# A change to a kernel

A Trainium2 kernel in Tile. Each change is traced through the code before it is run; then its result is given, and at the end why.

## The inputs

From the reference program:

~~~python
D_MODEL = 1024
BATCH = 1
SEQ = 512
DEPTH = 1
CTX_LEN = 256
GRID_W = 64
M_HEADS = 4
M_WIDTH = D_MODEL
M_HEAD_DIM = M_WIDTH // M_HEADS
CHUNK = 64
H_WIDTH = D_MODEL
HY_ORDER = 2
HY_EMB = 33
HY_BANDS = (HY_EMB - 1) // 2
HY_FILTER_WIDTH = 64
DECAY_TARGET = 1e-2
FAST_DECAY_PCT = 0.3
SLOW_DECAY_PCT = 1.5
SHORT_CONV = 3
D_FF = ((8 * D_MODEL + 3 * 256 - 1) // (3 * 256)) * 256
EPS = 1e-6
NEG = -1e30
K_OFF = 0
V_OFF = M_WIDTH
G_OFF = 2 * M_WIDTH
Q_OFF = G_OFF + 4 * M_HEADS
O_OFF = Q_OFF + M_WIDTH
HY_OFF = O_OFF + M_WIDTH
MG_OFF = HY_OFF + 3 * H_WIDTH
N_IN = MG_OFF + 2 * D_MODEL
R_O = O_OFF - Q_OFF
R_HY = HY_OFF - Q_OFF
R_GM = MG_OFF - Q_OFF
R_GH = R_GM + D_MODEL
kernel_name = "hybrid_mlstm_hyena_diffusion_block"
~~~

The reference program's inputs, by name, type and shape:

~~~text
x: float32 [1, 512, 1024]
c: float32 [1, 1024]
ctx: float32 [1, 256, 1024]
c_ctx: float32 [1024]
w_ada: float32 [1, 1024, 6144]
b_ada: float32 [1, 6144]
norm1_g: float32 [1, 1024]
w_in: float32 [1, 1024, 9232]
b_in: float32 [1, 9232]
kq_conv_w: float32 [1, 3, 2048]
kq_conv_b: float32 [1, 2048]
m_norm_g: float32 [1, 1024]
hy_conv_w: float32 [1, 3, 3072]
hy_conv_b: float32 [1, 3072]
hy_w1: float32 [1, 33, 64]
hy_b1: float32 [1, 64]
hy_w2: float32 [1, 64, 64]
hy_b2: float32 [1, 64]
hy_w3: float32 [1, 64, 64]
hy_b3: float32 [1, 64]
hy_w4: float32 [1, 64, 4096]
hy_freq: float32 [1, 64]
hy_decay: float32 [1, 2, 2, 1024]
hy_skip: float32 [1, 2, 1024]
w_pm: float32 [1, 1024, 1024]
w_ph: float32 [1, 1024, 1024]
w_out: float32 [1, 1024, 1024]
norm2_g: float32 [1, 1024]
ffn_w1: float32 [1, 1024, 2816]
ffn_w3: float32 [1, 1024, 2816]
ffn_w2: float32 [1, 2816, 1024]
final_g: float32 [1024]
~~~

## The kernel

This version passes the check below. Parts that the changes do not touch are left out, as marked.

~~~python
import math
import numpy as np
import concourse.bass as bass
import concourse.tile as tile
from concourse import mybir
F32 = mybir.dt.float32
F32R = mybir.dt.float32r
AF = mybir.ActivationFunctionType
ALU = mybir.AluOpType
PSUM = bass.MemoryType.PSUM
DRAM = bass.MemoryType.DRAM
D = 1024
SEQ = 512
CTX = 256
ROW = 64
NH = 4
DH = 256
DFF = 2816
KT = D // 128
FT = DFF // 128
EPS = 1e-6
NEG = -1e30
EMB = 33
SCRATCH = 8192
FW = 64
OFF_K, OFF_V, OFF_G, OFF_Q = 0, 1024, 2048, 2064
OFF_O = OFF_Q + D
OFF_H = OFF_O + D
OFF_GM = OFF_H + 3 * D
OFF_GH = OFF_GM + D
TWO_PI_HI = 6.28125
TWO_PI_LO = 2.0 * math.pi - 6.28125
MAGIC = 12582912.0
PI_IN = 3.1415925
VECS = [("cc", (KT, 2)), ("negt", (4,)), ("bin", (64,)), ("convw", (40, 3)), ("convb", (40,)), ("bada", (48, 2)),
        ("n1g", (KT, 2)), ("n2g", (KT,)), ("fing", (KT,)), ("mng", (KT,))]
def shape_constants():
# ... lines 38 to 65 left out
    c["sel"] = np.tile(np.concatenate([np.eye(8, dtype=f)] * 2, 0), (8, 1))
    c["mask"] = np.stack([np.where(s > tt, f(NEG), f(0)), np.where(s < tt, f(NEG), f(0))], 1)
    return c
def lay_out(inp):
    a = {k: np.asarray(v) for k, v in inp.items()}
    c = shape_constants()
    def feat(x):
        t = x.shape[0]
        return x.T.reshape(KT, 128, t).transpose(1, 0, 2)
    def cols(v):
        return v.reshape(-1, 128).T
    def ftiles(w):
        k, f = w.shape
        return w.reshape(k // 128, 128, f // 128, 128).transpose(2, 1, 0, 3)
    c["xT"] = feat(a["x"][0])
    c["cxT"] = feat(a["ctx"][0])
    c["cc"] = np.stack([a["c"][0], a["c_ctx"]], 1).reshape(KT, 128, 2).transpose(1, 0, 2)
    c["wada"] = a["w_ada"][0][:, 2048:].reshape(D, 32, 128).transpose(1, 2, 0)
    c["crow"] = a["c"]
    w = a["w_ada"][0][:, :2048].reshape(4, 2, 128, 2, 2, 2, 256)
# ... lines 86 to 94 left out
    c["bin"] = cols(b_in[idx])
    wv = w_in[:, OFF_V:OFF_G].reshape(2, 4, 128, NH, 256)
    c["wv"] = wv.transpose(3, 0, 2, 1, 4)
    c["wg"] = w_in[:, OFF_G:OFF_Q].reshape(2, 4, 128, 16).transpose(0, 2, 1, 3)
# ... lines 99 to 105 left out
    def two(w):
        r, k = w.shape
        o = np.zeros((2, r, 2, k), np.float32)
        o[0, :, 0] = o[1, :, 1] = w
        return o.reshape(2 * r, 2 * k)
# ... lines 111 to 136 left out
def build(nc, tc, I, out, dbg=None):
    from contextlib import ExitStack
    st = ExitStack()
    def pool(name, bufs=1, space=None, **kw):
        if space is not None:
            kw["space"] = space
        return tc.tile_pool(name=name, bufs=bufs, **kw)
    P0 = st.enter_context(pool("p0"))
    PW = st.enter_context(pool("pw"))
    psG = st.enter_context(pool("psg", 4, PSUM))
    psH = st.enter_context(pool("psh", 4, PSUM))
    PD = st.enter_context(pool("pd", 1, DRAM))
    act, dve, pe, gp = nc.scalar, nc.vector, nc.tensor, nc.gpsimd
    dma = nc.sync.dma_start
    store = nc.gpsimd.dma_start
    uid = [0]
    PR = [0]
    BUFS = {"hb": 6, "K": 2, "cx2": 2, "wr": 4, "dx": 6, "dy": 6, "st": 3, "s2": 6, "big": 16, "uh": 2, "ul": 2, "hTh": 8, "hTl": 8, "wa": 4}
    HOME = {}
    def T(p, shape, dt=F32, tag=None, bufs=None):
        uid[0] += 1
        p = HOME.get(tag, p)
        bufs = BUFS.get(tag, bufs)
        kw = {} if bufs is None else {"bufs": bufs}
        nm = f"{tag or 't'}_{uid[0]}"
        return p.tile(list(shape), dt, tag=tag or nm, name=nm, **kw)
    tails = []
    NQ, XA, AH, AQ, W0 = 4, (False, False), (2, 2), 2, (3, 0)
    def place(p, *tags):
        for tag, shape in tags:
            T(p, shape, F32, tag, 1)
    def bank(p=None):
        return T(p or psH, [128, 512], F32, "bank")
    def dump(name, ap):
        if dbg is not None and name in dbg:
            dma(dbg[name], ap)
    def load(p, key, shape, tag=None, src=None):
        t = T(p, shape, F32, tag or key)
        dma(t[:], I[key] if src is None else src)
        return t
    def split(hi, lo, x):
        act.activation(hi, x, AF.Copy)
        dve.tensor_sub(lo, x, hi.bitcast(F32))
    def mm3(o, wh, wl, xh, xl, first, last):
        pe.matmul(o, wh, xh, start=first, stop=False)
        pe.matmul(o, wh, xl, start=False, stop=False)
        return pe.matmul(o, wl, xh, start=False, stop=last)
    WMAX = 1088
    def wsplit(src, shape):
        n = int(np.prod(shape[1:]))
        raw = T(PW, [128, WMAX], F32, "wr")
        hi = T(PW, [128, WMAX], F32R, "wh", 4)
        lo = T(PW, [128, WMAX], F32R, "wl", 4)
        def view(t):
            v = t[:, :n]
            return v if len(shape) == 2 else v.rearrange("p (a b) -> p a b", a=shape[1])
        with tc.high_priority(PR[0]):
            if isinstance(src, list):
                for s, sl in src:
                    dma(view(raw)[:, :, sl], s)
            else:
                dma(view(raw), src)
            split(hi[:, :n], lo[:, :n], raw[:, :n])
        return view(hi), view(lo)
    nvec = sum(int(np.prod(v)) for _, v in VECS)
    vecs = T(P0, [128, nvec], F32, "vecs")
    dma(vecs[:], I["vecs"])
    vec, at = {}, 0
    for key, shp in VECS:
        m = int(np.prod(shp))
        v = vecs[:, at : at + m]
        vec[key] = v.rearrange("p (a b) -> p a b", a=shp[0]) if len(shp) == 2 else v
        at += m
    negt, bin_, convw, convb, bada = (vec[k] for k in ("negt", "bin", "convw", "convb", "bada"))
    n1g, n2g, fing, mng = (vec[k] for k in ("n1g", "n2g", "fing", "mng"))
    mats = T(P0, [128, 5, 128], F32, "mats")
    ident, flip, upto, since, ones = (mats[:, i] for i in range(5))
    negh = T(P0, [128, 8], F32, "negh")
    gp.memset(negh[:], -0.5)
    mngh = T(P0, [128, KT], F32, "mngh")
    dve.tensor_scalar_mul(mngh[:], mng, 0.5)
    bhalf = T(P0, [128, 64], F32, "bhalf")
    dve.tensor_scalar_mul(bhalf[:], bin_, 0.5)
    modT = T(P0, [128, 6, KT, 2], F32, "modT")
    silc = None
    FT_K, FT_Q, FT_O, FT_H, FT_GM, FT_GH = 0, 8, 16, 24, 48, 56
    CV_K, CV_Q, CV_H = 0, 8, 16
    convm = {}
    def ada_prepare(p):
        nonlocal silc
        silc = T(p, [128, KT, 32], F32, "silc")
        cc = vec["cc"]
        th = T(p, [128, KT, 2], F32, "cth")
        act.activation(th[:], cc, AF.Tanh, scale=0.5)
        cch = T(p, [128, KT, 2], F32, "cch")
        dve.tensor_scalar_mul(cch[:], cc, 0.5)
        dve.memset(silc[:], 0.0)
        dve.scalar_tensor_tensor(silc[:, :, 0:2], th[:], 1.0, cch[:], op0=ALU.add, op1=ALU.mult)
        cb2 = T(p, [128, 40], F32, "cb2")
        dve.tensor_tensor(cb2[:, 0:16], convw[:, 0:16, 1], bin_[:, 0:16], op=ALU.mult)
        dve.tensor_tensor(cb2[:, 16:40], convw[:, 16:40, 1], bin_[:, 24:48], op=ALU.mult)
        dve.tensor_add(cb2[:], cb2[:], convb)
        convm["b"] = cb2
    raws = []
    def ada_slots(p, half):
        def rows(tag, n=2):
            return [T(p, [128, 512], F32, tag)[:] for _ in range(n)]
        slots = [rows("hTh"), rows("hTh"), rows("hTl"), rows("hTl")]
        if half == 0:
            for _ in range(2):
                k = T(p, [128, 4, 512], F32, "K")
                slots += [[k[:, 0], k[:, 1]], [k[:, 2], k[:, 3]]]
        else:
            for t in ("dih", "dil", "gx1"):
                k = T(p, [128, 2, 512], F32, t, 1)
                slots.append([k[:, 0], k[:, 1]])
            slots.append(rows("cx2"))
        return slots
    def ada_load(p, half, slots):
        units = {}
        for kp in range(KT // 2):
            for a in range(2):
                if half == 0 and (kp, a) == W0:
                    dma(raws[0][:, :1024].rearrange("p (a b) -> p a b", a=KT), I["win"][FT_Q])
                u = slots.pop(0)
                for b in range(2):
                    dma(u[b], I["wada1"][half, kp, a, :, 2 * b : 2 * b + 2].rearrange("p a b -> p (a b)"))
                    for kk in range(2):
                        units[2 * kp + kk, 2 * a + b] = u[b][:, 256 * kk : 256 * kk + 256]
        return units
    def ada_first(p, half, units, tag):
        ps = bank()
        for k in range(KT):
            for g in range(4):
                m = pe.matmul(
                    ps[32 * g : 32 * g + 32, :256], silc[:, k, :], units[k, g], start=bool(k == 0), stop=bool(k == KT - 1)
                )
            if k < KT - 1:
                yield m.ins
        rows = T(p, [128, 512], F32, tag)
        copy = act.activation(rows[:, :256], ps[:, :256], AF.Copy)
        pt = bank()
        for j in range(2):
            mark = pe.transpose(pt[:, 128 * j : 128 * j + 128], rows[:, 128 * j : 128 * j + 128], ident)
        fs = slice(4 * half, 4 * half + 4)
        o = modT[:, 0:2, fs].rearrange("p a (b j) r -> p a b j r", b=2)
        i = pt[:, :256].rearrange("p (j a b r) -> p a b j r", j=2, a=2, b=2)[:, :, :, :, 0:2]
        b = bada[:, 0:16].rearrange("p (a k) r -> p a k r", a=2)[:, :, fs].rearrange("p a (b j) r -> p a b j r", b=2)
        for x in range(2):
            for y in range(2):
                dve.tensor_tensor(o[:, x, y], i[:, x, y], b[:, x, y], op=ALU.add)
        m = dve.scalar_tensor_tensor(amod[:, fs], modT[:, 1, fs], 1.0, n1g[:, fs], op0=ALU.add, op1=ALU.mult)
        yield mark.ins, m.ins, copy.ins
    def ada_later(first, last):
        for j in range(first, last):
            w = T(PW, [128, WMAX], F32, "wr")[:, :D]
            dma(w, I["wada"][j])
            s = modT[:, 2 + j // KT, j % KT, 0:1]
            dve.scalar_tensor_tensor(w, w, 1.0, crow[:], op0=ALU.mult, op1=ALU.mult, accum_out=s)
            if j % KT == KT - 1:
                m = modT[:, 2 + j // KT, :, 0]
                dve.tensor_tensor(m, m, bada[:, 16 + j - KT + 1 : 16 + j + 1, 0], op=ALU.add)
            yield
    def ada_row():
        th = T(PW, [128, WMAX], F32, "wr")[:, :D]
        dma(crow[:], I["crow"].broadcast_to([128, D]))
        act.activation(th, crow[:], AF.Tanh, scale=0.5)
        dve.tensor_scalar_mul(crow[:], crow[:], 0.5)
        dve.scalar_tensor_tensor(crow[:], th, 1.0, crow[:], op0=ALU.add, op1=ALU.mult)
    def rms_bcast(sums, nblk, pbank, p, tag):
        v = T(PW, [128, 8], F32, "rv", 2)
        for i, c in enumerate(sums if isinstance(sums, list) else [sums]):
            dve.tensor_scalar(v[:, i : i + c.shape[-1]], c, 1.0 / D, EPS, op0=ALU.mult, op1=ALU.add)
        r = T(PW, [128, 8], F32, "rr", 2)
        gp.tensor_tensor(r[:, :nblk], v[:, :nblk], negh[:, :nblk], op=ALU.pow)
        for b in range(nblk):
            pe.matmul(pbank[:, 128 * b : 128 * b + 128], r[:, b : b + 1].broadcast_to([128, 128]), ident, start=True, stop=True)
    def sq_sums(acc, x, k, nblk, p, tag, ps=None):
        n = 128 * nblk
        if k == 0:
            act.activation(acc[:, :n], x, AF.Square)
        else:
            sq = T(p, [128, 512], F32, tag)
            act.activation(sq[:, :n], x, AF.Square)
            dve.tensor_add(acc[:, :n], acc[:, :n], sq[:, :n])
        if k == KT - 1:
            for b in range(nblk):
                pe.matmul(ps[:, b : b + 1], acc[:, 128 * b : 128 * b + 128], ones[:, 0:1], start=True, stop=True)
    def filter_network(p, net):
        zT, w1, w2 = net[: 2 * EMB, :256], net[: 2 * EMB, 256:384], net[:, 384:512]
        w3, vec = net[:, 512:768].rearrange("p (a b) -> p a b", a=2), net[:, 768:772]
        F = T(p, [128, 4, SEQ], F32, "hb")
        x = zT
        for i in range(3):
            ps = bank()
            n = SEQ // 2
            if i < 2:
                pe.matmul(ps[:, :n], (w1, w2)[i], x, start=True, stop=True)
            else:
                for j in range(2):
                    pe.matmul(ps[:, n * j : n * j + n], w3[:, j], x, start=True, stop=True)
                n = SEQ
            u, k, y = F[:, 0, :n], F[:, 1, :n], F[:, 2 + i % 2, :n]
            dve.tensor_scalar(u, ps[:, :n], vec[:, i : i + 1], vec[:, 3:4], op0=ALU.add, op1=ALU.mult)
            dve.tensor_scalar(k, u, 1.0 / (2.0 * math.pi), MAGIC, op0=ALU.mult, op1=ALU.add)
            dve.tensor_scalar_sub(k, k, MAGIC)
            dve.scalar_tensor_tensor(u, k, -TWO_PI_HI, u, op0=ALU.mult, op1=ALU.add)
            dve.scalar_tensor_tensor(u, k, -TWO_PI_LO, u, op0=ALU.mult, op1=ALU.add)
            dve.tensor_scalar(u, u, PI_IN, -PI_IN, op0=ALU.min, op1=ALU.max)
            yield
            act.activation(y, u, AF.Sin)
            x = y
        stack = T(p, [128, SEQ], F32R, "astack", 1)
        tmp = T(p, [128, SEQ], F32R, "s2")
        act.activation(stack[:FW], x[:FW], AF.Copy)
        act.activation(tmp[FW:], x[FW:], AF.Copy)
        dve.tensor_sub(stack[FW:], x[FW:], tmp[FW:].bitcast(F32))
        yield stack
    def spectrum_load(p, o, c):
        dec, skip = spectrum_vectors(p, o, c)
        act.activation(dec[:], dec[:], AF.Abs)
        return dec, skip, wsplit(I["hw4"][o, c].rearrange("p f n -> p (f n)"), [128, 512])
    def spectrum_vectors(p, o, c):
        dec = T(p, [128, 512], F32, "fd", 1)
        dma(dec[:], I["hdec"][o, c].rearrange("a f n -> a (f n)").broadcast_to([128, 512]))
        skip = T(p, [1, 256], F32, "fs", 1)
        dma(skip[:], I["hskip"][o, c])
        return dec, skip
    def filter_spectrum(p, pk, stack, negt, tabs, o, c, loaded):
        th, tl = tabs
        dec, skip, (w4h, w4l) = loaded
        kk = T(p, [128, 4, 2, 256], F32, "hb")
        for r in range(4):
            win = kk[:, r].rearrange("p f n -> p (f n)")
            act.activation(win, dec[:], AF.Exp, scale=negt[:, r : r + 1])
            ps = bank()
            lhs = stack[:, 128 * r : 128 * r + 128]
            pe.matmul(ps[:], lhs, w4h, start=True, stop=False)
            pe.matmul(ps[:], lhs, w4l, start=False, stop=True)
            dve.tensor_tensor(win, ps[:], win, op=ALU.mult)
        sd = T(p, [128, 2, 4, 256], F32, "hb")
        dve.tensor_add(sd[:, 0], kk[:, :, 0], kk[:, :, 1])
        dve.tensor_sub(sd[:, 1], kk[:, :, 0], kk[:, :, 1])
        dve.tensor_add(sd[0:1, 0, 0], sd[0:1, 0, 0], skip[:])
        yield
        sh = T(p, [128, 2, 4, 256], F32R, "hb")
        sl = T(p, [128, 2, 4, 256], F32R, "hb")
        for i in range(2):
            split(sh[:, i], sl[:, i], sd[:, i])
        yield
        def acc(o_, terms):
            for i, (t, s, r) in enumerate(terms):
                mm3(o_, th[:, t], tl[:, t], sh[:, s, r], sl[:, s, r], i == 0, i == len(terms) - 1)
        def cosr(r):
            return 2 * r
        def nsin(r):
            return 2 * r + 1
        sin3, ncos1 = 8, 9
        f0, f2, oo, op = bank(), bank(), bank(), bank()
        acc(f0[:, :256], [(cosr(0), 0, 0)])
        acc(f0[:, 256:], [(nsin(0), 1, 0)])
        acc(f2[:, :256], [(cosr(2), 0, 2)])
        acc(f2[:, 256:], [(nsin(2), 1, 2)])
        acc(oo[:, :256], [(cosr(1), 0, 1), (cosr(3), 0, 3)])
        acc(oo[:, 256:], [(nsin(1), 1, 1), (nsin(3), 1, 3)])
        acc(op[:, :256], [(nsin(1), 0, 1), (sin3, 0, 3)])
        acc(op[:, 256:], [(ncos1, 1, 1), (cosr(3), 1, 3)])
        ee = T(p, [128, 4, 2, 256], F32, "hb")
        flat = ee[:].rearrange("p e r n -> p e (r n)")
        act.activation(flat[:, 1], f2[:], AF.Copy)
        act.activation(flat[:, 2], oo[:], AF.Copy)
        act.activation(flat[:, 3], op[:], AF.Copy)
        dve.tensor_add(flat[:, 0], f0[:], flat[:, 1])
        dve.tensor_sub(flat[:, 1], f0[:], flat[:, 1])
        K = T(pk, [128, 2, 4, 256], F32, "K")
        e = ee[:].rearrange("p e r n -> p r e n")
        dve.tensor_add(K[:, :, 0:2], e[:, :, 0:2], e[:, :, 2:4])
        dve.tensor_sub(K[:, :, 2:4], e[:, :, 0:2], e[:, :, 2:4])
        store(Kd[:, o, c], K[:])
    def long_conv(p, uh, ul, K, tabs, inv, mid, lag):
        th, tl = tabs
        ih, il = inv
        F = [None] * 4
        ee = T(p, [128, 4, 2, 256], F32, "hb")
        flat = ee[:].rearrange("p e r n -> p e (r n)")
        for a, b in ((0, 2), (1, 3)):
            F = []
            for r in (b, a):
                f = bank()
                for i in range(2):
                    mm3(f[:, 256 * i : 256 * i + 256], th[:, 2 * r + i], tl[:, 2 * r + i], uh[:, r], ul[:, r], True, True)
                F.append(f)
            fs = flat[:, 2 * a + 1]
            act.activation(fs, F[0][:], AF.Copy)
            dve.tensor_add(flat[:, 2 * a], F[1][:], fs)
            dve.tensor_sub(fs, F[1][:], fs)
        X = T(p, [128, 2, 4, 256], F32, "hb")
        E, E1, O, O1 = (ee[:, i] for i in range(4))
# ... lines 435 to 445 left out
        Y = T(p, [128, 2, 4, 256], F32, "hb")
        dve.tensor_sub(Y[:, 0], t1[:, 0], t1[:, 1])
        dve.tensor_add(Y[:, 1], t2[:, 0], t2[:, 1])
        PM = T(p, [128, 2, 2, 2, 256], F32, "hb")
        dve.tensor_add(PM[:, 0], Y[:, :, 0:2], Y[:, :, 2:4])
        dve.tensor_sub(PM[:, 1], Y[:, :, 0:2], Y[:, :, 2:4])
        G = T(p, [128, 4, 2, 256], F32, "hb")
        P_, R_ = PM[:, 0, :, 0], PM[:, 0, :, 1]
        M_, S_ = PM[:, 1, :, 0], PM[:, 1, :, 1]
# ... lines 455 to 474 left out
        return ys
    def gemm(ps, wh, wl, xh, xl, n, ks=range(KT)):
        for k in ks:
            m = mm3(ps[:, :n], wh[:, k], wl[:, k], xh[k][:, :n], xl[k][:, :n], k == 0, k == KT - 1)
        tails.append(m.ins)
    def behind(lag=0):
        return tc.issue_after(tails[-1 - lag])
    def conv3_late(p, b, n, row, cv, tag):
        cb = T(p, [128, 512], F32, tag)
        act.activation(cb[:, :n], b, AF.Identity, bias=convb[:, cv : cv + 1], scale=convw[:, cv, 1:2])
        taps3(cb, b, n, row, cv)
        return cb
    def taps3(cb, pb, n, row, cv):
        c3 = cb[:, :n].rearrange("p (r t) -> p r t", t=row)
        p3 = pb[:, :n].rearrange("p (r t) -> p r t", t=row)
        w0, w2 = convw[:, cv, 0:1], convw[:, cv, 2:3]
        dve.scalar_tensor_tensor(c3[:, :, 1:], p3[:, :, :-1], w0, c3[:, :, 1:], op0=ALU.mult, op1=ALU.add)
        dve.scalar_tensor_tensor(c3[:, :, :-1], p3[:, :, 1:], w2, c3[:, :, :-1], op0=ALU.mult, op1=ALU.add)
    def conv3(p, ps, n, row, ft, cv, tag, keep=None):
        with tc.high_priority(PR[0]):
            pb = T(p, [128, 512], F32, tag)
            cb = T(p, [128, 512], F32, keep or tag)
            act.activation(cb[:, :n], ps[:, :n], AF.Identity, bias=convm["b"][:, cv : cv + 1], scale=convw[:, cv, 1:2])
            act.activation(pb[:, :n], ps[:, :n], AF.Identity, bias=bin_[:, ft : ft + 1])
            taps3(cb, pb, n, row, cv)
        return cb
    def hy_tile(p, hT, which, i, tag, keep=None):
        ft = FT_H + 8 * which + i
        wh, wl = wsplit(I["win"][ft], [128, KT, 128])
        ps = bank(psG)
        gemm(ps, wh, wl, hT[0], hT[1], SEQ)
        return conv3(p, ps, SEQ, ROW, ft, CV_H + 8 * which + i, tag, keep)
    def to_tokens(cv):
        ps = bank()
        v = cv[:].rearrange("p (m r) -> p r m", r=4)
        for r in range(4):
            pe.transpose(ps[:, 128 * r : 128 * r + 128], v[:, r], ident)
        return ps[:].rearrange("p (r n) -> p r n", r=4)
# ... lines 513 to 517 left out
    od = T(PD, [128, KT, SEQ], F32, "od")
    vd = T(PD, [128, NH, 6, 256], F32, "vd")
    hmd = T(PD, [128, KT, SEQ], F32, "hmd")
    y2d = T(PD, [128, KT, SEQ], F32, "y2d")
    gates = T(P0, [128, 6, 16], F32, "gates")
    bgb = T(P0, [128, 16], F32, "bgb")
    dma(bgb[:], I["bg"].broadcast_to([128, 16]))
    NV = 258
    def v_weights(h):
        w = 272 if h == 0 else 256
        parts = []
        for kh in range(2):
            src = [(I["wv"][h, kh], slice(0, 256))]
            if h == 0:
                src.append((I["wg"][kh], slice(256, 272)))
            parts.append(wsplit(src, [128, 4, w]))
        return parts
    def v_head(p, h, parts):
# ... lines 536 to 539 left out
        for b0 in range(0, 6, per):
            ps = bank(psG)
            for j in range(per):
                b = b0 + j
                src, tb = (hT, b) if b < 4 else (hcT, b - 4)
                tk = slice(128 * tb, 128 * tb + 128)
                o = ps[:, 256 * j : 256 * j + w]
                for k in range(KT):
                    wh, wl = (z[:, k % 4] for z in parts[k // 4])
                    xh, xl = src[0][k][:, tk], src[1][k][:, tk]
                    pe.matmul(o, xh, wh, start=bool(k == 0), stop=False)
                    pe.matmul(o, xh, wl, start=False, stop=False)
# ... lines 552 to 562 left out
    def silu2(p, c, n, dst):
        with tc.high_priority(PR[0]):
            th = T(p, [128, 512], F32, "s2")
            act.activation(th[:, :n], c[:, :n], AF.Tanh, scale=0.5)
            dve.scalar_tensor_tensor(th[:, :n], th[:, :n], 1.0, c[:, :n], op0=ALU.add, op1=ALU.mult)
            store(dst, th[:, :n])
    def k_tile(p, ft):
        wh, wl = wsplit(I["win"][ft], [128, KT, 128])
        ps, pc = bank(psG), bank(psG)
        gemm(ps, wh, wl, hT[0], hT[1], SEQ)
        gemm(pc, wh, wl, hcT[0], hcT[1], CTX)
        c = conv3(p, ps, SEQ, ROW, ft, CV_K + ft, "s2")
        silu2(p, c, SEQ, kd[:, ft, :SEQ])
        c = conv3(p, pc, CTX, CTX, ft, CV_K + ft, "s2")
        silu2(p, c, CTX, kd[:, ft, SEQ:])
    def q_tile(p, i):
        wh, wl = wsplit(I["win"][FT_Q + i], [128, KT, 128])
        ps = bank(psG)
        gemm(ps, wh, wl, hT[0], hT[1], SEQ)
        c = conv3(p, ps, SEQ, ROW, FT_Q + i, CV_Q + i, "s2")
        silu2(p, c, SEQ, qd[:, i])
    def q_late(p, i):
        c = conv3_late(p, qb[i], SEQ, ROW, CV_Q + i, "s2")
        silu2(p, c, SEQ, qd[:, i])
    def gate_tile(p, ft, dst, tag="s2"):
        wh, wl = wsplit(I["win"][ft], [128, KT, 128])
        ps = bank(psG)
        gemm(ps, wh, wl, hT[0], hT[1], SEQ)
        with tc.high_priority(PR[0]):
            g = T(p, [128, SEQ], F32, tag)
            act.activation(g[:], ps[:], AF.Tanh, bias=bhalf[:, ft : ft + 1], scale=0.5)
            store(dst, g[:])
    G = {}
    def gate_math(p):
        pack = T(p, [128, 2048], F32, "hb")
        used = [0]
        def S(n, tag, dt=F32):
            if dt != F32 or tag in ("ad", "ao", "ax", "em"):
                return T(P0, [128] + n, dt, tag)
            m = int(np.prod(n))
            v = pack[:, used[0] : used[0] + m]
            used[0] += m
            if len(n) > 1:
                nm = "abcd"[: len(n)]
                v = v.rearrange(f"p ({' '.join(nm)}) -> p {' '.join(nm)}", **{q: w for q, w in zip(nm, n)})
            return v
# ... lines 609 to 630 left out
        L = ps[:, 0:48].rearrange("p (b d h) -> p b d h", b=6, d=2)
# ... lines 632 to 638 left out
        LF, B = lb[:, 0], lb[:, 1]
# ... lines 640 to 685 left out
        R = S([14, 2, 4], "rt")
# ... lines 687 to 719 left out
    def target_rows():
        rr = T(PM_, [128, 512], F32R, "rrow")
        for q, (g0, n) in enumerate(((0, 4), (4, 4), (8, 3), (11, 3))):
            pr = bank()
            for j in range(n):
                pe.transpose(pr[:16, 128 * j : 128 * j + 128], G["rhl"][:, g0 + j].bitcast(F32), ident)
            act.activation(rr[32 * q : 32 * q + 16, : 128 * n], pr[:16, : 128 * n], AF.Copy)
        G["rr"] = rr
    PIECE = (
# ... lines 729 to 731 left out
    def parts(dt=F32):
        return T(PM_, [128, 10, 128], dt, "dy"), T(PM_, [128, 8, 128], dt, "dx")
    def piece(w, d, s):
        t0, n, i, off = PIECE[d][s]
        return w[i][:, off : off + n]
# ... lines 737 to 739 left out
        def rows(q, n, masked=False):
            ps = bank()
            g = slice(32 * q, 32 * q + 16)
            s_ = sel[g, 4 * d + h : 4 * d + h + 1].broadcast_to([16, 128])
            pe.matmul(ps[:, :n], s_, rr[g, :n], start=True, stop=not masked)
            if masked:
                pe.matmul(ps[:, :n], identr[:], mask[:, d : d + 1].broadcast_to([128, 4, 128]), start=False, stop=True)
            return ps
        def put(s, b0, n, ps, c0, bias):
            act.activation(
                piece(w, d, s)[:, b0 : b0 + n], ps[:, c0 : c0 + 128 * n].rearrange("p (a b) -> p a b", a=n), AF.Exp, bias=bias
            )
# ... lines 752 to 763 left out
    def load_head(h):
        kh, kl = (T(PT, [128, 2048], F32R, "K")[:, :1536].rearrange("p (a b) -> p a b", a=2) for _ in range(2))
        qh, ql = T(PT, [128, 2, SEQ], F32R, "uh"), T(PT, [128, 2, SEQ], F32R, "ul")
        def staged(src, n, hi, lo, a=None):
            t = T(PW, [128, WMAX], F32, "wr")[:, :n]
            if a:
                t = t.rearrange("p (a b) -> p a b", a=a)
            dma(t, src)
            split(hi, lo, t)
        staged(qd[:, 2 * h : 2 * h + 2], 2 * SEQ, qh[:], ql[:], 2)
        if h == 0:
            fill(next(cf))
        for i in range(2):
            staged(kd[:, 2 * h + i], SEQ + CTX, kh[:, i], kl[:, i])
        if h == 0:
            fill(next(cf))
        Vh, Vl = T(PM_, [128, 6, NV], F32R, "vh"), T(PM_, [128, 6, NV], F32R, "vl")
        gp.memset(Vh[:, :, 256:257].bitcast(F32), 1.0)
# ... lines 782 to 786 left out
    def weigh(h, qq, kk, Dm):
        (qh, ql), (kh, kl) = qq, kk
        for s in (4, 5, 0, 1, 2, 3):
            ps = bank()
            tk = slice(128 * s, 128 * s + 128)
            for i in range(2):
                mm3(ps[:], kh[:, i, tk], kl[:, i, tk], qh[:, i], ql[:, i], i == 0, i == 1)
            for d in range(2):
                t0, n = PIECE[d][s][:2]
                dst = piece(Dm[d], d, s)
                sv = ps[:, 128 * t0 : 128 * (t0 + n)].rearrange("p (a b) -> p a b", a=n)
                dve.scalar_tensor_tensor(dst, sv, 1.0 / 64, dst, op0=ALU.mult, op1=ALU.mult)
    def halves(Dm):
        wh, wl = parts(F32R), parts(F32R)
        for i in (1, 0):
            split(wh[i][:], wl[i][:], Dm[i][:])
        return wh, wl
    def values(h, d, W, V, den, hs):
        (wh, wl), (Vh, Vl) = W, V
        for t in range(4):
            ps = bank(psG)
            src = [4, 5] + [s for s in range(4) if (s <= t if d == 0 else s >= t)]
            for j, s in enumerate(src):
                b = t - PIECE[d][s][0]
                m = mm3(ps[:, :NV], piece(wh, d, s)[:, b], piece(wl, d, s)[:, b], Vh[:, s], Vl[:, s], j == 0, j == len(src) - 1)
            tails.append(m.ins)
            dn = den[:, d, t : t + 1]
            act.activation(dn, ps[:, 256:257], AF.Abs)
            dve.tensor_tensor(dn, dn, G["em"][:, d, t, h : h + 1], op=ALU.max)
            dve.reciprocal(dn, dn)
            if d == 0:
                act.activation(hs[:, t], ps[:, :256], AF.Copy, scale=dn)
            else:
                dve.scalar_tensor_tensor(hs[:, t], ps[:, :256], dn, hs[:, t], op0=ALU.mult, op1=ALU.add)
    def head_norm(hs):
        for t in range(4):
            stt = T(PM_, [128, 6], F32, "bst", 2)
            mv = T(PM_, [128, 2], F32, "mv", 2)
            rs = T(PM_, [128, 1], F32, "rs", 2)
            dve.bn_stats(out=stt[:], in_=hs[:, t])
            dve.bn_aggr(out=mv[:], in_=stt[:])
            dve.tensor_scalar_add(rs[:], mv[:, 1:2], EPS)
            gp.tensor_tensor(rs[:], rs[:], negh[:, :1], op=ALU.pow)
            dve.tensor_scalar(hs[:, t], hs[:, t], mv[:, 0:1], rs[:], op0=ALU.subtract, op1=ALU.mult)
    def head_out(h, hs):
        pt = [bank(), bank()]
        for t in range(4):
            for i in range(2):
                pe.transpose(pt[i][:, 128 * t : 128 * t + 128], hs[:, t, 128 * i : 128 * i + 128], ident)
        for i in range(2):
            hg = T(PM_, [128, 512], F32, "s2")
            act.activation(hg[:], pt[i][:], AF.Copy, scale=mngh[:, 2 * h + i : 2 * h + i + 1])
            o = T(PM_, [128, SEQ], F32, "s2")
            dma(o[:], od[:, 2 * h + i])
            dve.scalar_tensor_tensor(hg[:], o[:], 1.0, hg[:], op0=ALU.add, op1=ALU.mult)
            store(hmd[:, 2 * h + i], hg[:])
    P1 = ExitStack()
    PT = st.enter_context(pool("pt"))
    HOME.update({t: PT for t in ("hTh", "hTl", "K", "uh", "ul", "s2")})
    amod = T(P0, [128, KT, 2], F32, "amod")
    PH = P1.enter_context(pool("ph"))
# ... lines 848 to 853 left out
    fl = T(PH, [128, 10, 128], F32R, "dfl", 1)
    def tables(key, hi, lo, n):
        for j in range(0, n, 8):
            m = min(8, n - j)
            raw = T(PW, [128, WMAX], F32, "wr")
            v = raw[:, : 128 * m].rearrange("p (a b) -> p a b", a=m)
            dma(v, I[key][:, j : j + m])
            split(hi[:, j : j + m], lo[:, j : j + m], v)
    def spectrum(o, c, loaded=None):
        return filter_spectrum(PH, PH, stack, negt, (fh, fl), o, c, loaded or spectrum_load(PH, o, c))
    xt, cxt = [], []
    network = filter_network(PH, net)
    next(network)
    xt, cxt = [], []
    sums = bank()
    ax_, ac_ = T(PH, [128, 512], F32, "s2"), T(PH, [128, 512], F32, "s2")
    for q in range(4):
        t = T(PH, [128, 2, SEQ], F32, ("uh", "ul")[q % 2])
        dma(t[:], I["xT"][:, 2 * q : 2 * q + 2])
        for j in range(2):
# ... lines 874 to 882 left out
    def ahead(n):
        for _ in range(n):
            m = next(ada)
        return m
    for k in range(KT):
        sq_sums(ax_, xt[k], k, 4, PH, "s2", sums)
    next(network)
    ahead(AH[0])
    xb = bank()
    rms_bcast(sums[:, :4], 4, xb, PH, "s2")
    next(network)
    ahead(AH[1])
    for k in range(4):
        dve.tensor_tensor(xt[k], xt[k], xb[:], op=ALU.mult)
    early = []
    def early_split(i):
        raw, *hl = [
            v[:, :1024].rearrange("p (a b) -> p a b", a=KT) for v in (raws[i], T(PW, [128, WMAX], F32R, "wh", 4), T(PW, [128, WMAX], F32R, "wl", 4))
        ]
        first = act.activation(hl[0], raw, AF.Copy).ins
        early.append(hl)
        yield first
        dve.tensor_sub(hl[1], raw, hl[0].bitcast(F32))
    e0 = early_split(0)
    with tc.issue_after(next(e0)):
        tr, am, copy = ahead(8 - AH[0] - AH[1])
    with tc.issue_after(am):
# ... lines 910 to 920 left out
    hT = ([], [])
    def modulate(x, hi, lo, k, i, on_act):
        a_, b_ = amod[:, k, i : i + 1], modT[:, 0, k, i : i + 1]
        high = act.activation(hi, x, AF.Identity, bias=b_, scale=a_).ins
        t = x if on_act else T(PH, [128, 512], F32, "s2")[:, : x.shape[-1]]
        if on_act:
            act.activation(t, x, AF.Identity, bias=b_, scale=a_)
        else:
            dve.tensor_scalar(t, x, a_, b_, op0=ALU.mult, op1=ALU.add)
        return high, dve.tensor_sub(lo, t, hi.bitcast(F32)).ins
    def modulated(p):
        for k in range(4 * p, 4 * p + 4):
            for i, t in enumerate(("hTh", "hTl")):
                hT[i].append(T(PT, [128, SEQ], F32R, t))
            low = modulate(xt[k], hT[0][k][:], hT[1][k][:], k, 0, XA[p])
        return low
    def part(i, p):
        gemm(qps[i], *early[i], *hT, SEQ, range(4 * p, 4 * p + 4))
        if p:
            act.activation(qb[i], qps[i][:], AF.Identity, bias=bin_[:, FT_Q + i : FT_Q + i + 1])
    high, low = modulated(0)
    qps = [bank(psG) for _ in range(NQ)]
    with tc.issue_after(high), tc.issue_after(low):
        list(early_split(1))
        stack = next(network)
        act.activation(dec[:], dec[:], AF.Abs)
        w4s = T(PH, [128, 2, 512], F32R, "hb")
        split(w4s[:, 0], w4s[:, 1], w4r)
        list(early_split(2))
        for k in range(4, KT):
            dve.tensor_tensor(xt[k], xt[k], xb[:], op=ALU.mult)
        list(early_split(3))
    sp0 = spectrum(*sp.pop(0), (dec, skip, (w4s[:, 0], w4s[:, 1])))
    for i in range(AQ):
        part(i, 0)
    next(sp0)
    ada = ada_first(PH, 1, units[1], "s2")
    tr, am, copy = ahead(8)
    for i in range(AQ, NQ):
        part(i, 0)
    with tc.issue_after(high), tc.issue_after(low):
        split(fh[:], fl[:], fr)
    high, low = modulated(1)
    qb = [T(PH, [128, 512], F32, "cx2")[:] for _ in range(2)]
    g = T(PH, [128, 2, 512], F32, "gx1", 1)
    qb += [g[:, 0], g[:, 1]]
    with tc.issue_after(high), tc.issue_after(low):
        part(0, 1)
        csums, cb_ = bank(), bank()
        for k in range(KT):
            sq_sums(ac_, cxt[k], k, 2, PH, "s2", csums)
        next(sp0)
        part(1, 1)
        rms_bcast(csums[:, :2], 2, cb_, PH, "s2")
        part(2, 1)
        for k in range(KT):
            dve.tensor_tensor(cxt[k], cxt[k], cb_[:, :CTX], op=ALU.mult)
        part(3, 1)
        list(sp0)
    hch = T(PH, [128, KT, CTX], F32R, "hb")
    hcl = T(PH, [128, KT, CTX], F32R, "hb")
    hcT = ([hch[:, k] for k in range(KT)], [hcl[:, k] for k in range(KT)])
    for k in range(KT):
        modulate(cxt[k], hcT[0][k], hcT[1][k], k, 1, True)
    ih = T(PH, [128, 8, 128], F32R, "dih", 1)
    il = T(PH, [128, 8, 128], F32R, "dil", 1)
    def fetch(o, c):
        K = T(PH, [128, 2, 4, 256], F32, "K")
        dma(K[:], Kd[:, o, c])
        return K
    later = ada_later(0, 3 * KT)
    def background():
        next(later, None)
    open_spectrum = []
    def next_spectrum(between=None):
        if open_spectrum:
            with behind():
                list(open_spectrum.pop())
        if between:
            between(PH)
        if sp:
            open_spectrum.append(spectrum(*sp.pop(0)))
            next(open_spectrum[0])
            next(open_spectrum[0])
    for h in range(NH):
        v_head(PH, h, v_weights(h))
        PR[0] = 600
        if h:
            q_late(PH, h - 1)
        next_spectrum()
    q_late(PH, NQ - 1)
    tables("dfti", ih, il, 8)
    for ft in range(KT):
        k_tile(PH, ft)
        if ft % 2 == 0:
            next_spectrum(gate_math if ft == 0 else None)
    fills = []
    B0, BF, LAG = 0, ((2, 1, 2), (2, 2, 1), (2, 2, 1), (2, 4, 1)), (0, 0)
    CF = (2, 1, 0, 1, 1, 1)
    for i in range(KT):
        if i >= NQ:
            fills.append(lambda i=i: q_tile(PH, i))
        fills.append(lambda i=i: gate_tile(PH, FT_O + i, od[:, i]))
    for ft, i in ((FT_GH, 1), (FT_GM, 0)):
        for k in range(KT):
            fills.append(lambda ft=ft, i=i, k=k: gate_tile(PT, ft + k, gmd[:, i, k]))
    def fill(n):
        for _ in range(n):
            if fills:
                fills.pop(0)()
    def signal(c):
        u = (T(PH, [128, 4, 256], F32R, "uh"), T(PH, [128, 4, 256], F32R, "ul"))
        g1 = T(PH, [128, 4, 256], F32, "gx1", 1)
        def finish(which, i, cv):
            sl = slice(128 * i, 128 * i + 128)
            with behind():
                tk = to_tokens(cv)
            if which == 0:
                split(u[0][:, :, sl], u[1][:, :, sl], tk)
            else:
                act.activation(g1[:, :, sl], tk, AF.Copy)
        last = None
        for which in range(2):
            for i in range(2):
                cv = hy_tile(PH, hT, which, 2 * c + i, "s2")
                if last:
                    finish(*last)
                last = which, i, cv
        return (u, g1), lambda: finish(*last)
    nxt, end = signal(0)
    fill(B0)
    end()
    for c in range(4):
        u, g1 = nxt
        x2 = []
        def mid0():
            fill(BF[c][0])
            x2.extend(hy_tile(PH, hT, 2, 2 * c + i, "s2", "cx2") for i in range(2))
        def mid1():
            ahead.append(signal(c + 1) if c < 3 else None)
            fill(BF[c][1])
        ahead = []
        ys = long_conv(PH, u[0], u[1], fetch(0, c), (fh, fl), (ih, il), mid0, LAG[0])
        z = T(PH, [128, 4, 256], F32, "hb")
        v = (T(PH, [128, 4, 256], F32R, "uh"), T(PH, [128, 4, 256], F32R, "ul"))
        for q in range(2):
            qs = slice(2 * q, 2 * q + 2)
            dve.tensor_tensor(z[:, qs], ys[q][:].rearrange("p (r n) -> p r n", r=2), g1[:, qs], op=ALU.mult)
            split(v[0][:, qs], v[1][:, qs], z[:, qs])
        ys = long_conv(PH, v[0], v[1], fetch(1, c), (fh, fl), (ih, il), mid1, LAG[1])
        y2 = T(PH, [128, 4, 256], F32, "hb")
        for q in range(2):
            act.activation(y2[:, 2 * q : 2 * q + 2], ys[q][:].rearrange("p (r n) -> p r n", r=2), AF.Copy)
        fill(BF[c][2])
        if c < 3:
            nxt, end = ahead[0]
            end()
        with behind():
            for i in range(2):
                ps = bank()
                for r in range(4):
                    pe.transpose(ps[:, 128 * r : 128 * r + 128], y2[:, r, 128 * i : 128 * i + 128], ident)
                g2 = x2[i][:].rearrange("p (m r) -> p m r", r=4)
                dve.tensor_tensor(g2, ps[:].rearrange("p (r m) -> p m r", r=4), g2, op=ALU.mult)
                store(hhd[:, 2 * c + i], x2[i][:])
    P1.close()
    crow = T(st.enter_context(pool("pc")), [128, D], F32, "crow")
    ada_row()
    cf = iter(CF)
    PMS = ExitStack()
    PM_ = PMS.enter_context(pool("pm", reuse_waits="tile"))
    place(PM_, ("rrow", [128, 512]), ("mask", [128, 256]), ("identr", [128, 128]), ("sel", [128, 8]), ("selr", [128, 8]),
          ("dy", [128, 1280]), ("dx", [128, 1024]))
    def reload(src, hi, lo):
        xs = ([], [])
        for k in range(KT):
            t = scr()
            dma(t[:], src[:, k])
            xs[0].append(hi())
            xs[1].append(lo())
            split(xs[0][-1][:], xs[1][-1][:], t[:])
        return xs
    def scr():
        return T(PT, [128, SEQ], F32, "s2")
    def slots(tag, dt=F32R):
        return lambda: T(PT, [128, SEQ], dt, tag)
    def ph_tiles():
        hh = reload(hhd, slots("hTh"), slots("hTl"))
        for d in range(KT):
            wh, wl = wsplit(I["wph"][d], [128, KT, 128])
            ps = bank(psG)
            gemm(ps, wh, wl, hh[0], hh[1], SEQ)
            g = scr()
            dma(g[:], gmd[:, 1, d])
            dve.scalar_tensor_tensor(g[:], g[:], 1.0, ps[:], op0=ALU.add, op1=ALU.mult)
            store(y2d[:, d], g[:])
            background()
            yield
    fill(next(cf))
    heads = {0: load_head(0)}
    sel = T(PM_, [128, 8], F32R, "sel")
    selr = load(PM_, "sel", [128, 8], "selr")
    act.activation(sel[:], selr[:], AF.Copy)
    mask = T(PM_, [128, 2, 128], F32R, "mask")
    maskr = load(PM_, "mask", [128, 2, 128], "s2")
    act.activation(mask[:], maskr[:], AF.Copy)
    identr = T(PM_, [128, 128], F32R, "identr")
    act.activation(identr[:], ident, AF.Copy)
    target_rows()
    def start(h):
        L = heads.get(h) or load_head(h)
        return L, [decay(h, d) for d in range(2)]
    L, Dm = start(0)
    fill(next(cf))
    weigh(0, L[0], L[1], Dm)
    fill(next(cf))
    W = [halves(Dm[d]) for d in range(2)]
    fill(next(cf))
    while fills:
        fill(1)
    ph = ph_tiles()
    PHN = ((1, 0), (1, 1), (1, 1), (0, 0))
    done = []
    def beside(h, i):
        for _ in range(PHN[h][i]):
            next(ph)
    def late(_=None):
        if done:
            with behind():
                head_out(*done.pop())
    for h in range(NH):
        nxt = start(h + 1) if h + 1 < NH else None
        den = T(PM_, [128, 2, 4], F32, "den", 2)
        hs = T(PM_, [128, 4, 256], F32, "hs", 2)
        values(h, 0, W[0], L[2], den, hs)
        late(hs)
        beside(h, 0)
        if nxt:
            weigh(h + 1, nxt[0][0], nxt[0][1], nxt[1])
        values(h, 1, W[1], L[2], den, hs)
        if nxt:
            Wn = [halves(nxt[1][d]) for d in range(2)]
        beside(h, 1)
        head_norm(hs)
        done.append((h, hs))
        if nxt:
            L, W = nxt[0], Wn
    next(ph)
    late()
    for _ in ph:
        pass
    PMS.close()
    PF = st.enter_context(pool("pf", reuse_waits="tile"))
    BUFS["big"] = 36
    g1h = T(P0, [128, KT], F32, "g1h")
    g2h = T(P0, [128, KT], F32, "g2h")
    am2 = T(P0, [128, KT], F32, "am2")
    def big(dt=F32R):
        return T(PF, [128, SEQ], dt, "big")
    def half(t, hf):
        return t[:, 256 * hf : 256 * hf + 256]
    hm = reload(hmd, big, big)
    y = ([], [])
    for d in range(KT):
        wh, wl = wsplit(I["wpm"][d], [128, KT, 128])
        ps = bank(psG)
        gemm(ps, wh, wl, hm[0], hm[1], SEQ)
        g = scr()
        dma(g[:], gmd[:, 0, d])
        t = scr()
        dma(t[:], y2d[:, d])
        dve.scalar_tensor_tensor(g[:], g[:], 1.0, ps[:], op0=ALU.add, op1=ALU.mult)
        dve.tensor_add(g[:], g[:], t[:])
        y[0].append(big())
        y[1].append(big())
        split(y[0][-1][:], y[1][-1][:], g[:])
        background()
    dve.tensor_scalar_mul(g1h[:], modT[:, 2, :, 0], 0.5)
    def out_tile(ps, n, d, g, c0, x, xo, acc):
        sl = slice(c0, c0 + n)
        dve.scalar_tensor_tensor(xo[:, sl], ps[:, :n], g[:, d : d + 1], x[:, sl], op0=ALU.mult, op1=ALU.add)
        sq = acc if d == 0 else scr()
        act.activation(sq[:, sl], xo[:, sl], AF.Square)
        if 0 < d < KT - 1:
            dve.tensor_add(acc[:, sl], acc[:, sl], sq[:, sl])
        return sq
    def half_rms(acc, sq, hf):
        cols = []
        for b in range(2):
            sl = slice(256 * hf + 128 * b, 256 * hf + 128 * b + 128)
            s_ = bank()[:, 0:1]
            pe.matmul(s_, acc[:, sl], ones[:, 0:1], start=True, stop=False)
            pe.matmul(s_, sq[:, sl], ones[:, 0:1], start=False, stop=True)
            cols.append(s_)
        rb = bank()
        rms_bcast(cols, 2, rb, PF, "s2")
        return rb
    xq = [T(PT, [128, 4, SEQ], F32, "K") for _ in range(2)]
    x1, xr = [v[:, i] for v in xq for i in range(4)], []
    acc1 = scr()
    LAST = 3
    for d in range(KT):
        xr.append(scr())
        dma(xr[-1][:], I["xT"][:, d])
        if d < KT - LAST:
            wh, wl = wsplit(I["wout"][d], [128, KT, 128])
            ps = bank(psG)
            gemm(ps, wh, wl, y[0], y[1], SEQ)
            out_tile(ps, SEQ, d, g1h, 0, xr[d], x1[d], acc1)
            background()
    for _ in range(LAST):
        background()
    dve.scalar_tensor_tensor(am2[:], modT[:, 4, :, 0], 1.0, n2g, op0=ALU.add, op1=ALU.mult)
    ws = [wsplit(I["wout"][d], [128, KT, 128]) for d in range(KT - LAST, KT)]
    h2 = ([slots("hTh")() for _ in range(KT)], [slots("hTl")() for _ in range(KT)])
    for hf in range(2):
        for d in range(KT - LAST, KT):
            wh, wl = ws[d - KT + LAST]
            ps = bank(psG)
            gemm(ps, wh, wl, [half(t, hf) for t in y[0]], [half(t, hf) for t in y[1]], 256)
            sq = out_tile(ps, 256, d, g1h, 256 * hf, xr[d], x1[d], acc1)
        rb = half_rms(acc1, sq, hf)
        for k in range(KT):
            t = scr()
            sh = modT[:, 3, k, 0:1]
            dve.scalar_tensor_tensor(t[:, :256], half(x1[k], hf), am2[:, k : k + 1], rb[:, :256], op0=ALU.mult, op1=ALU.mult)
            act.activation(half(h2[0][k], hf), t[:, :256], AF.Identity, bias=sh)
            dve.scalar_tensor_tensor(half(h2[1][k], hf), t[:, :256], sh, half(h2[0][k], hf).bitcast(F32), op0=ALU.add, op1=ALU.subtract)
    ff = ([], [])
    later = ada_later(3 * KT, 4 * KT)
    lead = {}
    jobs = [("w1", 0), ("w3", 0), ("w1", 1)]
    wlead = [wsplit(I[n][f], [128, KT, 128]) for n, f in jobs]
    for hf in range(2):
        for (n, f), (wh, wl) in zip(jobs, wlead):
            if hf == 0:
                lead[n, f] = bank(psG)
            gemm(half(lead[n, f], hf), wh, wl, [half(t, hf) for t in h2[0]], [half(t, hf) for t in h2[1]], 256)
    def up(n, f):
        if (n, f) in lead:
            return lead[n, f]
        wh, wl = wsplit(I[n][f], [128, KT, 128])
        ps = bank(psG)
        gemm(ps, wh, wl, h2[0], h2[1], SEQ)
        return ps
    for f in range(FT):
        pa = up("w1", f)
        pb = up("w3", f)
        t = scr()
        act.activation(t[:], pa[:], AF.Tanh, scale=0.5)
        dve.scalar_tensor_tensor(t[:], t[:], 1.0, pa[:], op0=ALU.add, op1=ALU.mult)
        dve.tensor_tensor(t[:], t[:], pb[:], op=ALU.mult)
        if f < 4:
            pair = T(PT, [128, 2, SEQ], F32R, ("uh", "ul")[f % 2])
            hl = pair[:, 0], pair[:, 1]
        else:
            hl = big(), big()
        for i in range(2):
            ff[i].append(hl[i])
        split(hl[0][:], hl[1][:], t[:])
        background()
    dve.tensor_scalar_mul(g2h[:], modT[:, 5, :, 0], 0.5)
    acc2 = scr()
    def last_norm(hf, sq):
        rb = half_rms(acc2, sq, hf)
        r2 = rb[:, :256].rearrange("p (a n) -> p a n", a=1).broadcast_to([128, 2, 256])
        for d in range(0, KT, 2):
            t = scr()[:].rearrange("p (a n) -> p a n", a=2)
            dve.tensor_tensor(t, xq[d // 4][:, d % 4 : d % 4 + 2, 256 * hf : 256 * hf + 256], r2, op=ALU.mult)
            dma(half2(out, d, hf), t)
    def half2(o, d, hf):
        return o[:, d : d + 2, 256 * hf : 256 * hf + 256]
    for d in range(KT):
        ws = []
        for k0 in (0, 8, 16):
            n = min(8, FT - k0)
            wh, wl = wsplit(I["w2"][d, :, k0 : k0 + n], [128, n, 128])
            ws += [(wh[:, k], wl[:, k]) for k in range(n)]
        for c0, n in ((0, SEQ),) if d < KT - 1 else ((0, 256), (256, 256)):
            ps = bank(psG)
            sl = slice(c0, c0 + n)
            for k in range(FT):
                mm3(ps[:, :n], ws[k][0], ws[k][1], ff[0][k][:, sl], ff[1][k][:, sl], k == 0, k == FT - 1)
            sq = out_tile(ps, n, d, g2h, c0, x1[d], x1[d], acc2)
            act.activation(x1[d][:, sl], x1[d][:, sl], AF.Copy, scale=fing[:, d : d + 1])
            if n < SEQ:
                last_norm(c0 // 256, sq)
    st.close()
def kernel(**inputs):
    import concourse.bacc as bacc
    from concourse.bass_utils import run_bass_kernel_spmd
    nc = bacc.Bacc("TRN2", target_bir_lowering=False, num_devices=1, dynamic_dma_scratch_size=SCRATCH)
    arrays = lay_out(inputs)
    aps = {k: nc.dram_tensor(f"in_{k}", v.shape, F32, kind="ExternalInput").ap() for k, v in arrays.items()}
    o = nc.dram_tensor("out_y", (128, KT, SEQ), F32, kind="ExternalOutput").ap()
    with tile.TileContext(nc) as tc:
        build(nc, tc, aps, o)
    r = run_bass_kernel_spmd(nc, [{f"in_{k}": v for k, v in arrays.items()}], core_ids=[0])
    y = r.results[0]["out_y"]
    return np.ascontiguousarray(y.transpose(2, 1, 0).reshape(1, SEQ, D))
~~~

## The check

Each version is built for the chip and then run in the instruction-level simulator with its race detector on. The run must end, and the outputs must be finite and agree with the reference within bounds. A version can fail by a data race, a semaphore race, a deadlock, NaN or inf, wrong values, a read of memory that it has not written, or a refusal by the build. The simulator fills memory that was never written with NaN and refuses most reads of bytes that still belong to an earlier tile. Tile gives a tile its slot at its first write; tiles of one tag take their slots in the order in which the code first writes them, while other ready work may be reordered; a deadlock over slots is found when the kernel is built.

## Change 1, to the kernel above

~~~diff
--- before.py
+++ after.py
@@ -288,9 +288,16 @@
         m = dve.scalar_tensor_tensor(amod[:, fs], modT[:, 1, fs], 1.0, n1g[:, fs], op0=ALU.add, op1=ALU.mult)
         yield mark.ins, m.ins, copy.ins
     def ada_later(first, last):
-        for j in range(first, last):
+        def wada(j):
             w = T(PW, [128, WMAX], F32, "wr")[:, :D]
             dma(w, I["wada"][j])
+            return w
+        nxt = wada(first)
+        yield
+        for j in range(first, last):
+            w = nxt
+            if j + 1 < last:
+                nxt = wada(j + 1)
             s = modT[:, 2 + j // KT, j % KT, 0:1]
             dve.scalar_tensor_tensor(w, w, 1.0, crow[:], op0=ALU.mult, op1=ALU.mult, accum_out=s)
             if j % KT == KT - 1:
@@ -1085,15 +1092,14 @@
                 store(hhd[:, 2 * c + i], x2[i][:])
     P1.close()
     crow = T(st.enter_context(pool("pc")), [128, D], F32, "crow")
-    ada_row()
     cf = iter(CF)
     PMS = ExitStack()
     PM_ = PMS.enter_context(pool("pm", reuse_waits="tile"))
     place(PM_, ("rrow", [128, 512]), ("mask", [128, 256]), ("identr", [128, 128]), ("sel", [128, 8]), ("selr", [128, 8]),
           ("dy", [128, 1280]), ("dx", [128, 1024]))
-    def reload(src, hi, lo):
+    def reload(src, hi, lo, ks=range(KT)):
         xs = ([], [])
-        for k in range(KT):
+        for k in ks:
             t = scr()
             dma(t[:], src[:, k])
             xs[0].append(hi())
@@ -1134,6 +1140,7 @@
     fill(next(cf))
     weigh(0, L[0], L[1], Dm)
     fill(next(cf))
+    ada_row()
     W = [halves(Dm[d]) for d in range(2)]
     fill(next(cf))
     while fills:
@@ -1154,6 +1161,14 @@
         hs = T(PM_, [128, 4, 256], F32, "hs", 2)
         values(h, 0, W[0], L[2], den, hs)
         late(hs)
+        if h == NH - 1:
+            sp_ = [T(PT, [128, 2048], F32R, "K") for _ in range(2)]
+            parts_ = [[v[:, 512 * j : 512 * j + 512] for j in range(4)] for v in sp_]
+            for i, tag in enumerate(("uh", "ul")):
+                v = T(PT, [128, 2, SEQ], F32R, tag)
+                parts_[i] += [v[:, 0], v[:, 1]]
+            its = [iter(v) for v in parts_]
+            hm = reload(hmd, lambda: next(its[0]), lambda: next(its[1]), range(6))
         beside(h, 0)
         if nxt:
             weigh(h + 1, nxt[0][0], nxt[0][1], nxt[1])
@@ -1179,7 +1194,8 @@
         return T(PF, [128, SEQ], dt, "big")
     def half(t, hf):
         return t[:, 256 * hf : 256 * hf + 256]
-    hm = reload(hmd, big, big)
+    rest = reload(hmd, big, big, range(6, KT))
+    hm = hm[0] + rest[0], hm[1] + rest[1]
     y = ([], [])
     for d in range(KT):
         wh, wl = wsplit(I["wpm"][d], [128, KT, 128])
~~~

### Trace

**Step 1. The hunks.**
- `ada_later`: the load moves into `wada(j)`. There is one load before the loop, a new bare `yield`, and then load j+1 ahead of the multiply for j. It touches tag `wr` (4 slots), `crow` and `modT[:, 2:6, :, 0]`.
- `ada_row()` moves from just after the allocation of `crow` to after `weigh(0, ...)` and a `fill`. It touches `crow` and one `wr` tile.
- `reload` gains `ks`, with default `range(KT)`.
- At `h == NH - 1`, two `K` tiles, one `uh` and one `ul` are taken, and `hmd[:, 0..5]` is reloaded into them.
- After `PMS.close()` only k = 6, 7 go into `big`, and the lists are joined.

**Step 2. `ada_row` and `crow`.** Is `crow` written before its first reader? The readers are the `scalar_tensor_tensor` lines in `ada_later`, driven by `background()`. `background()` is printed in `ph_tiles`, the `wpm` loop, the `wout` part and the FFN. `ph = ph_tiles()` is created after the moved call, and a generator body runs only at `next`. The write of `crow` therefore precedes every printed read. The omitted lines of `load_head` cannot be inspected.

**Step 3. Slots of `wr`.** Could a prefetched tile held across yields starve the four slots? At a middle trip, w_j holds one slot while `wsplit` tiles come and go through the other three, each freed by its own `split`. Then w_{j+1} takes a slot, and w_j is released by its multiply, which needs only w_j and `crow`. Neither waits on a later `wr` tile, so the printed order gives no cycle.

**Step 4. How many resumptions does the generator need?** Before the change, each `next` did one j, so 24 calls covered `ada_later(0, 3 * KT)`, j = 0..23. After it:
- call 1: loads j = 0 and stops at the bare `yield`, with no multiply;
- call 2: loads 1, multiplies 0;
- call 9: multiplies 7 and adds the bias for `modT[:, 2, :, 0]`;
- call 17: multiplies 15, bias for `modT[:, 3]`;
- call 24: loads 23, multiplies 22;
- call 25: multiplies 23, and adds the bias for `modT[:, 4]`.

So 25 calls are needed.

**Step 5. How many calls are made?** `ph_tiles` calls `background()` once for each of 8 d. All of them run, since `for _ in ph: pass` drains the rest. That gives 8. The `wpm` loop has `for d in range(KT)` with `background()`, giving 16. The `wout` loop calls it only under `if d < KT - LAST`, so d = 0..4, giving 21. `for _ in range(LAST): background()` adds 3, giving 24.

The next line is `dve.scalar_tensor_tensor(am2[:], modT[:, 4, :, 0], 1.0, n2g, ...)`. There is no call 25 before it. The next printed `background()` is in the FFN loop, after `later = ada_later(3 * KT, 4 * KT)` has replaced the old generator. The multiply for j = 23 is never emitted.

**Step 6. What lies in `modT[:, 4, 7, 0]`?** For j = 23, `s = modT[:, 2 + 23 // 8, 23 % 8, 0:1]`, which is exactly that column. Is there another writer? `ada_first` writes `modT[:, 0:2, fs]` only. The bias add `dve.tensor_tensor(m, m, bada[...])` for row 4 sits under `j % KT == KT - 1`, so it belongs to j = 23 and is lost too. No printed line memsets `modT`. It lives in `P0`, the first SBUF pool, open to the end, so no earlier tile supplies finite bytes. The column holds the simulator's NaN fill.

The columns 0..6 of row 4 are written by accumulators but lack their bias, which would be finite but wrong.

**Step 7. Where the NaN goes.** `am2[:, 7]` becomes (NaN + 1) * n2g = NaN. For k = 7, the multiply by `am2[:, k : k + 1]` makes the whole tile `t` NaN, so `h2[0][7]` and `h2[1][7]` are NaN. The `w1` and `w3` matmuls contract over k = 0..7, so every element of `pa` and `pb` is NaN, as are `ff`, the `w2` sums and the output. Other rows are complete in time: `g1h` reads row 2 (finished at call 9), and `sh` reads row 3 (finished at call 17). The second generator needs 9 calls and gets 22 from `for f in range(FT)`, so row 5 is complete.

**Step 8. Early reload: data.** Are `hmd[:, 0..5]` stored by then? At h = 3, `late(hs)` pops (2, hs) and runs `head_out(2)`, storing indices 4 and 5. Heads 0 and 1 went earlier. The reload follows in program order, and Tile tracks the DRAM tile. Indices 6 and 7 are stored by the final `late()`, before `rest`.

**Step 9. Early reload: slots and shapes.** The last `K` readers are in `weigh(3, ...)`, emitted at h = 2, as are those of `uh` and `ul`. Each of the new lists gets four 512-wide slices of a 2048 tile plus two from a pair, which is 6 for `range(6)`. Later, `xq` takes the `K` slots at its first write in `out_tile`, after all `wpm` matmuls that read `hm`. The `big` demand falls from 16 tiles to 4. The operands remain F32R SBUF slices, legal for the split and the matmul. No fault is found here.

**Step 10. Weighing.** The relocations hold on the printed lines, and no slot cycle appears to stop the build. The fault is the extra bare `yield` against exactly 24 resumptions, and it occurs on every schedule. It is rooted in a column never written. `modT` as a tile is written elsewhere, and the unwritten column carries NaN into `am2` and on to the output. The likeliest report is therefore NaN, with a direct report of an unwritten read as the near alternative. The missing bias on the other seven columns is masked by it.

Verdict before the run: it produces NaN or inf (chance of passing: 3 in 100).

### Result

The version read memory that it had not written, or went out of bounds.

~~~text
RuntimeError: Attempt to read data for sbuf tensor modT_6_78 (id: 11) accessed memory that's partially uninitialized
~~~

## Trying a fix

Step 5 found this fault: 24 resumptions where step 4 needs 25. The message's partly uninitialized `modT_6_78` is `modT`, whose row 4, column 7 belongs to j = 23. One more resumption before `am2` supplies it and keeps the early first load that the bare yield gives.

~~~diff
--- before.py
+++ after.py
@@ -1245,5 +1245,5 @@
             out_tile(ps, SEQ, d, g1h, 0, xr[d], x1[d], acc1)
             background()
-    for _ in range(LAST):
+    for _ in range(LAST + 1):
         background()
     dve.scalar_tensor_tensor(am2[:], modT[:, 4, :, 0], 1.0, n2g, op0=ALU.add, op1=ALU.mult)
~~~

Calls now number 8 + 8 + 5 + 4 = 25, so the multiply for j = 23 and the bias of row 4 precede `am2`. The second generator needs 9 calls and still gets 22. The extra call takes no new `wr` tile. The remaining risk is a fault in the early reload of `hmd` or the moved `ada_row()`, which the first message could have hidden; the printed slots and orders show none. Chance of passing: 90 in 100.

The patched version passed the check.

The pass confirms the count: with 25 resumptions the read of `modT` before `am2` is covered. The patch cures the fault and adds no ordering; the prefetch, the moved `ada_row()` and the early reload of `hmd` all stay. Dropping the bare `yield` would also make 24 calls enough, but give up the load-only first call. The moved call and the reload were not tested alone, and the patched version was not run on a chip.

## Why change 1 failed

The deciding rule is Python's: a generator runs from one `yield` to the next for each `next`. The counts come from the code. Before the change each call did one j, so 24 calls sufficed.

A chip would be harmed too (not run): column 7 would be stale and columns 0 to 6 would lack their bias, so `am2` would be wrong.

The trace in hindsight. The trace reached the real cause, but its first-ranked symptom was not the one reported. Steps 4 and 5 decided it, and their counts recompute.

Step 10 missed in "The likeliest report is therefore NaN": the run stopped at a read of the partly unwritten `modT` tile, which that step ranked only as the near alternative. The NaN path in step 7 was not run.

The missing bias that step 6 named is real; in the patched version call 25 issues the add.

The run got past the build, so the slot question of step 3 is settled against a build deadlock. The pass of the patched version supports steps 8 and 9 in simulation. Step 2 left `load_head` open, and the pass shows no fault there.

To carry over. When a generator of background work is turned into a prefetching one with an added priming `yield`, recount the resumptions its callers make before the first read of each of its results. Nothing in `next(later, None)` reports a generator that was left one step short; its default only absorbs calls past the end.
